# A change to a kernel

A Trainium2 kernel in Tile. Each change is traced through the code before it is run; then its result is given, and at the end why.

## The inputs

From the reference program:

~~~python
D_MODEL = 1024
BATCH = 1
SEQ = 512
DEPTH = 2
GRID_W = 64
N_HEADS = 16
HEAD_DIM = D_MODEL // N_HEADS
NA_ROWS = 8
NA_COLS = 16
NA_QCOLS = NA_COLS
NA_KCOLS = 2 * NA_COLS
GQA_KV_HEADS = 4
GQA_GROUP = N_HEADS // GQA_KV_HEADS
Q_BLOCK = 128
ROPE_THETA = 10000.0
ROPE_PAIRS = HEAD_DIM // 4
N_GROUPS = 4
EXPERTS_PER_GROUP = 8
N_EXPERTS = N_GROUPS * EXPERTS_PER_GROUP
TOP_K = 2
D_EXPERT = D_MODEL // 2
MOE_BLOCK = 128
N_MIXERS = 2
N_NA_LAYERS = (DEPTH + 1) // 2
N_GQA_LAYERS = DEPTH // 2
DEEPNORM_ALPHA = (2 * DEPTH) ** 0.25
DEEPNORM_BETA = (8 * DEPTH) ** -0.25
ADA_INIT = 0.2
LN_EPS = 1e-5
RMS_EPS = 1e-6
kernel_name = "hybrid_natten_gqa_hmoe_deepnorm"
_drawn_inputs = setup_inputs
def setup_inputs(seed: int = 0) -> dict:
    key = jax.random.key(seed)
    ks = jax.random.split(key, 20)
    f32 = jnp.float32
    D = D_MODEL
    inv = D ** -0.5
    kvd = GQA_KV_HEADS * HEAD_DIM
    def nrm(k, shape, scale):
        return jax.random.normal(k, shape, f32) * scale
    na_cols = jnp.concatenate([jnp.ones((2 * D,), f32), jnp.full((D,), DEEPNORM_BETA, f32)])
    gqa_cols = jnp.concatenate([jnp.ones((D + kvd,), f32), jnp.full((kvd,), DEEPNORM_BETA, f32)])
    return {
        "x": nrm(ks[0], (BATCH, SEQ, D), 1.0),
        "c": nrm(ks[1], (BATCH, D), 1.0),
        "ada_w": nrm(ks[2], (DEPTH, D, 6 * D), ADA_INIT * inv),
        "ada_b": nrm(ks[3], (DEPTH, 6 * D), 0.01),
        "ln_g": 1.0 + nrm(ks[4], (DEPTH, 2, D), 0.01),
        "ln_b": nrm(ks[5], (DEPTH, 2, D), 0.01),
        "na_w_qkv": nrm(ks[6], (N_NA_LAYERS, D, 3 * D), inv) * na_cols,
        "na_rpb": nrm(ks[7], (N_NA_LAYERS, N_HEADS, 2 * NA_ROWS - 1, 2 * NA_COLS - 1), 0.1),
        "na_w_o": nrm(ks[8], (N_NA_LAYERS, D, D), inv * DEEPNORM_BETA),
        "gqa_w_qkv": nrm(ks[9], (N_GQA_LAYERS, D, D + 2 * kvd), inv) * gqa_cols,
        "gqa_q_norm": 1.0 + nrm(ks[10], (N_GQA_LAYERS, HEAD_DIM), 0.01),
        "gqa_k_norm": 1.0 + nrm(ks[11], (N_GQA_LAYERS, HEAD_DIM), 0.01),
        "gqa_w_o": nrm(ks[12], (N_GQA_LAYERS, D, D), inv * DEEPNORM_BETA),
        "moe_w_group": nrm(ks[13], (DEPTH, D, N_GROUPS), inv),
        "moe_b_group": nrm(ks[14], (DEPTH, N_GROUPS), 0.01),
        "moe_w_expert": nrm(ks[15], (DEPTH, D, N_EXPERTS), inv),
        "moe_b_expert": nrm(ks[16], (DEPTH, N_EXPERTS), 0.01),
        "moe_w_gate": nrm(ks[17], (DEPTH, N_EXPERTS, D, D_EXPERT), inv),
        "moe_w_up": nrm(ks[18], (DEPTH, N_EXPERTS, D, D_EXPERT), inv),
        "moe_w_down": nrm(ks[19], (DEPTH, N_EXPERTS, D_EXPERT, D), (D_EXPERT ** -0.5) * DEEPNORM_BETA),
    }
def setup_inputs(seed=0):
    import zlib
    import numpy as np
    out = dict(_drawn_inputs(seed))
    spreads = {}
    factors = {'ada_b': 3.914,
     'na_rpb': 8.0,
     'gqa_q_norm': 26.347,
     'gqa_k_norm': 27.419,
     'moe_b_group': 6.971,
     'moe_b_expert': 6.032}
    for name, (base, spread) in spreads.items():
        noise = np.random.default_rng([zlib.crc32(name.encode()), seed]).standard_normal(out[name].shape)
        drawn = base * np.exp(spread * noise) if base else spread * noise
        out[name] = __import__('jax').numpy.asarray(drawn.astype(out[name].dtype))
    for name, factor in factors.items():
        out[name] = (out[name] * factor).astype(out[name].dtype)
    return out
~~~

## The kernel

This version passes the check below. Parts that the changes do not touch are left out, as marked.

~~~python
import numpy as np
from contextlib import ExitStack
import concourse.bass as bass
import concourse.tile as tile
from concourse import mybir
from concourse.bass import ds
F32 = mybir.dt.float32
F32R = mybir.dt.float32r
BF16 = mybir.dt.bfloat16
I32 = mybir.dt.int32
AF = mybir.ActivationFunctionType
OP = mybir.AluOpType
AX = mybir.AxisListType
PSUM = bass.MemoryType.PSUM
P = 128
D = 1024
S = 512
NT = S // P
KD = D // P
H = 16
HD = 64
E = 32
F = 512
CAP = 64
NITEM = 16
DEPTH = 2
ALPHA = (2 * DEPTH) ** 0.25
LN_EPS = 1e-5
RMS_EPS = 1e-6
BIG = 1.0e30
NWB = 5
# ... lines 32 to 39 stand in the diff
class Trunk:
    def __init__(self, ctx, tc, a, out, dbg=None):
        self.ctx, self.tc, self.nc, self.a, self.out = ctx, tc, tc.nc, a, out
        self.dbg = dbg or {}
        self.wl = []
        rest = [(0, j) for j in range(4, 12)] + [(1, j) for j in range(12)]
        take = lambda n: [rest.pop(0) for _ in range(n)]
        self.vada = [take(n) for n in VADA]
        self.qada = [take(n) for n in QADA]
        self.pada = rest
        self.wi = 0
        self.wt = {}
        self.wpos = {}
# ... lines 53 to 56 left out
    def plan(self):
        a, wl = self.a, self.wl
        def add(key, ap, dst=None):
# ... lines 60 to 74 left out
        for g in range(4):
            aq(g // 2, g % 2)
            aq(2 + g // 2, g % 2)
            if g == 0:
                for l in range(DEPTH):
                    direct(("adab", l), a["adab"][l], self.mod[l][0:NR])
# ... lines 81 to 87 left out
        for n, t in self.late:
            direct(n, bcast(a[n], [P, 36]) if n[:2] == "rb" else a[n], t)
# ... lines 90 to 173 left out
        u = pool.tile([P, n], F32, name=tag + "u", bufs=2)
        if n == 1:
            nc.vector.scalar_tensor_tensor(u, r, t, r, op0=OP.mult, op1=OP.mult)
        else:
            nc.vector.tensor_tensor(u, r, r, op=OP.mult)
            nc.vector.tensor_tensor(u, u, t, op=OP.mult)
        nc.vector.tensor_scalar(u, u, -0.5 * extra, 1.5 * extra, op0=OP.mult, op1=OP.add)
        out = r if out is None else out
        nc.vector.tensor_tensor(out, r, u, op=OP.mult)
        return out
    def mm(self, out, l, r, start, stop, **kw):
        self.nc.tensor.matmul(out, l, r, start=start, stop=stop, **kw)
    def tr(self, out, in_):
# ... lines 187 to 198 stand in the diff
        cst = ctx.enter_context(tc.tile_pool(name="cst", bufs=1))
        self.wpool = ctx.enter_context(tc.tile_pool(name="wp", bufs=NWB))
        ctx.enter_context(tc.manual_schedule(engines={mybir.EngineType.SP}))
        self.X = [cst.tile([P, D], F32, name=f"X{t}") for t in range(NT)]
        self.mod = [cst.tile([P, F], F32, name=f"mod{l}") for l in range(DEPTH)]
        self.col = [cst.tile([P, 4, KD], F32, name=f"col{l}") for l in range(DEPTH)]
        def const(name, *shape):
            return name, cst.tile([P, *shape], F32, name="c_" + name)
        self.early = [const("c", KD), const("ident", P), const("indc", NR)]
        self.late = [const("lnc", DEPTH, 4, KD), const("iota64", CAP), const("iom", E)]
        self.late += [const(f"rb{l}", 36) for l in range(DEPTH)] + [const(f"wr{l}", KD, 36) for l in range(DEPTH)]
# ... lines 210 to 215 stand in the diff
        for l in range(DEPTH):
            self.layer(l)
    def late_consts(self):
        nc, cst = self.nc, self.cst
        self.tri = cst.tile([P, P], BF16, name="trib")
        nc.gpsimd.memset(self.tri, 1.0)
        nc.gpsimd.affine_select(self.tri, self.tri, pattern=[[1, P]], compare_op=OP.is_gt, fill=0.0,
                                base=0, channel_multiplier=-1)
        self.ones = cst.tile([P, P], BF16, name="ones")
        nc.gpsimd.memset(self.ones, 1.0)
    def ada_cols(self, pool, mod, dst, js, tag):
        nc = self.nc
        pc = pool.tile([P, 4, NR], F32, name=tag)
        for i in range(4):
            self.mm(pc[:, i, :], mod[:, 128 * i:128 * i + 128], self.indc, True, True)
        for n, j, one in js:
            nc.vector.tensor_scalar(dst[:, n].rearrange("p (j i) -> p j i", j=2),
                                    pc[:, :, j:j + 2].rearrange("p i j -> p j i"), one, None, op0=OP.add)
    def row(self, ps, l, j):
        self.mm(ps, bcast(self.indc[:, j:j + 1], [P, P]), self.mod[l], True, True)
    def dve_ada(self, pool, pp, l, j, n=3):
# ... lines 237 to 242 left out
                if h == 0 and k == 0:
                    nc.vector.tensor_scalar(acc, w[:, k, :], s, None, op0=OP.mult)
                else:
                    nc.vector.scalar_tensor_tensor(acc, w[:, k, :], s, acc, op0=OP.mult, op1=OP.add)
        self.accs.append((j, acc))
        self.accl = l
        if len(self.accs) >= n or j == 11:
            self.flush(pp)
    def flush(self, pp):
        n, l = 32 * len(self.accs), self.accl
        if n:
            ps = pp.tile([P, F], F32, name="pt")
            for i, (j, acc) in enumerate(self.accs):
# ... lines 256 to 261 stand in the diff
        nc.vector.tensor_tensor(out_b, b, sc, op=OP.mult)
        nc.vector.tensor_tensor(out_b, out_b, sh, op=OP.add)
    def transp(self, k, pp, tag):
        ps = pp.tile([P, S], F32, name=tag, **({"bufs": 2} if tag == "pt" else {}))
        for t in range(NT):
            self.tr(ps[:, 128 * t:128 * t + 128], self.X[t][:, 128 * k:128 * k + 128])
        return ps
    def put_hT(self, k, ps, hH, hL, sc, sh, pool, act):
        nc = self.nc
        nc.scalar.activation(hH[:, k, :], ps, AF.Identity, scale=sc[:, k:k + 1], bias=sh[:, k:k + 1])
        f = pool.tile([P, S], F32, name="hf", bufs=2)
        if act:
            nc.scalar.activation(f, ps, AF.Identity, scale=sc[:, k:k + 1], bias=sh[:, k:k + 1])
        else:
            nc.vector.tensor_scalar(f, ps, sc[:, k:k + 1], sh[:, k:k + 1], op0=OP.mult, op1=OP.add)
        nc.vector.tensor_tensor(hL[:, k, :], f, hH[:, k, :].bitcast(F32), op=OP.subtract)
    def mixer0(self, oT, right):
# ... lines 279 to 282 left out
        with tc.tile_pool(reuse_waits="tile", name="v0", bufs=1) as vp:
            V = vp.tile([P, NT, D], F32, name="V")
            V6 = vp.tile([P, NT - 1, D], F32, name="V6")
            ht = tc.tile_pool(reuse_waits="tile", name="ht0", bufs=1, side="right")
            hp = ht.__enter__()
            hH = hp.tile([P, KD, S], F32R, name="hTH")
            hL = hp.tile([P, KD, S], F32R, name="hTL")
            with tc.tile_pool(reuse_waits="tile", name="m0", bufs=1) as pool, tc.tile_pool(reuse_waits="tile", name="m0p", bufs=1, space=PSUM) as pp:
                self.values(pool, pp, ad, hH, hL, V, V6)
            with tc.tile_pool(reuse_waits="tile", name="n0", bufs=1) as pool, tc.tile_pool(reuse_waits="tile", name="n0p", bufs=2, space=PSUM) as pp:
                def done():
                    self.flush(pp)
                    ht.__exit__(None, None, None)
# ... lines 296 to 302 stand in the diff
        self.nh, self.wh = self.slots(l, pool), pool
        hk = [(h, kh) for h in range(2) for kh in range(2)]
        w = [self.W(("wo", l, *z), True) for z in hk]
        wH, wL = {}, {}
        for z, x in zip(hk, w):
            wH[z] = pool.tile([P, 2048], F32R, name=f"w{self.nh}")
            wL[z] = self.W(("wl", l, *z), True)
            self.free.append(0)
            for k in range(4):
                c = slice(512 * k, 512 * k + 512)
                nc.scalar.activation(wH[z][:, c], x[:, c], AF.Copy)
                eng = nc.gpsimd if l or k % 2 else nc.vector
                eng.tensor_tensor(wL[z][:, c], x[:, c], wH[z][:, c].bitcast(F32), op=OP.subtract)
        return wH, wL
    def values(self, pool, pp, ad, hH, hL, V, V6):
# ... lines 318 to 320 left out
        self.Zo = self.cst.tile([P, 64], F32, name="Zo")
        nc.gpsimd.memset(self.Zo, 0.0)
        nc.gpsimd.memset(self.Zo[:, 32:33], 1.0)
        for l in range(DEPTH):
            nc.gpsimd.memset(self.mod[l], 0.0)
        csil = self.csil = self.cst.tile([P, KD], F32, name="csil")
# ... lines 327 to 334 left out
        def first(g):
# ... lines 336 to 338 left out
            for j in (j0, 2 + j0):
# ... lines 340 to 345 left out
                if j == j0:
                    for k in (2 * g, 2 * g + 1):
                        xT[k] = pool.tile([P, S], F32, name="xT", bufs=4)
                        px = self.transp(k, pp, "tx")
                        if k % 2:
                            nc.scalar.activation(xT[k], px, AF.Copy)
# ... lines 352 to 354 left out
            pc = pp.tile([P, 2, NR], F32, name="pt")
            for i in range(2):
                self.mm(pc[:, i, :], mo[:, 128 * i:128 * i + 128], self.indc, True, False)
                c0 = 256 * c + 128 * i
                self.mm(pc[:, i, :], self.mod[0][0:32, c0:c0 + 128], self.indc[0:32], False, True)
# ... lines 360 to 370 left out
        def halves(h, g):
# ... lines 372 to 374 left out
            return self.split(pool, wq["v"][:, x:x + 1024], [P, 1024], 4)
        first(0)
        first(1)
        whl = halves(0, 0)
        for h in range(2):
            acc = [pp.tile([P, S], F32, name="pj", bufs=4) for _ in range(NT)]
            for g in range(4):
                if h == 0 and 0 < g < 3:
                    first(g + 1)
                (wh, wl), whl = whl, halves(h + g // 3, (g + 1) % 4) if h + g < 4 else None
# ... lines 385 to 389 left out
            for t in range(NT):
                nc.vector.tensor_copy(V[:, t, c], acc[t])
                if t < NT - 1:
                    nc.scalar.activation(V6[0:64, t, c], acc[t][64:128], AF.Copy)
                if t:
                    nc.scalar.activation(V6[64:128, t - 1, c], acc[t][0:64], AF.Copy)
        for z in self.vada[0] + self.vada[1]:
            self.dve_ada(ad, pp, *z)
    def neighbours(self, pool, pp, ad, hH, hL, V, V6, oT, done):
        nc, a = self.nc, self.a
        wqk = {}
        def project(i):
            qk = []
            for n in range(2):
                if i % 2 == 0:
                    wqk[n] = self.W(("qk", n, i // 2)).rearrange("p (k n) -> p k n", k=KD)
                wh, wl = self.split(pool, wqk[n][:, :, 128 * (i % 2):128 * (i % 2) + 128], [P, 1024], 3)
                wh, wl = (z.rearrange("p (k n) -> p k n", k=KD) for z in (wh, wl))
                ps = pp.tile([P, S], F32, name="pj")
# ... lines 409 to 412 left out
                qk.append(pool.tile([P, S], F32, name=f"qk{n}", bufs=2))
                if n == 0:
                    nc.vector.tensor_scalar(qk[n], ps, HD ** -0.5, None, op0=OP.mult)
                else:
                    nc.scalar.activation(qk[n], ps, AF.Copy)
            return qk
        def attention(i, q, k):
# ... lines 420 to 422 left out
            for b in range(4):
# ... lines 424 to 429 left out
                pss = [pp.tile([P, 256], F32, name="ps", bufs=3) for _ in range(2)]
# ... lines 431 to 439 left out
                pt = pp.tile([P, 2, 2, P], F32, name="pt")
                for h in range(2):
                    for kt in range(2):
                        self.tr(pt[:, h, kt, :], pr[:, h, 128 * kt:128 * kt + 128])
                t = pool.tile([P, 2, 2, P], F32, name="pts", bufs=3)
                nc.scalar.activation(t, pt, AF.Copy)
                for kt in range(2):
                    for h in range(2):
                        hs = slice(128 * i + 64 * h, 128 * i + 64 * h + 64)
                        vv = (V[:, kt, hs], V6[:, kt, hs], V6[:, 1 + kt, hs], V[:, 2 + kt, hs])[b]
                        self.mm(po[64 * h:64 * h + 64, b, :], vv, t[:, h, kt, :], kt == 0, kt == 1)
            self.scaled(pool, pp, oT[i // 4][:, i % 4, :].rearrange("p (b q) -> p b q", b=4), po, rz)
        q, k = project(0)
        for i in range(8):
            if i == 7:
# ... lines 455 to 460 stand in the diff
                for z in self.qada[i]:
                    self.dve_ada(ad, pp, *z)
    def mixer1(self, st):
        nc, a, tc = self.nc, self.a, self.tc
        qv = st.enter_context(tc.tile_pool(reuse_waits="tile", name="qv1", bufs=1))
        kHL = [qv.tile([P, 4, S], F32R, name=n) for n in ("kHH", "kLL")]
        V = qv.tile([P, NT, 256], F32, name="V")
        qS = [qv.tile([P, NT, 4, P], F32R, name=f"qS{c}") for c in range(4)]
# ... lines 469 to 475 stand in the diff
                nc.gpsimd.tensor_tensor(rt[:, i], rt[:, i % 2], bcast(gn[:, i:i + 1, :], [P, NT, HD]), op=OP.mult)
            hH = pool.tile([P, KD, S], F32R, name="hTH")
            hL = pool.tile([P, KD, S], F32R, name="hTL")
# ... lines 479 to 485 stand in the diff
                wh, wl = whl[k // 4]
                c = slice(256 * (k % 4), 256 * (k % 4) + 256)
                for t in range(NT):
                    ts = slice(128 * t, 128 * t + 128)
                    po = acc[t].rearrange("p h d -> p (h d)")
                    self.mm(po, hH[:, k, ts], wh[:, c], k == 0, False)
                    self.mm(po, hH[:, k, ts], wl[:, c], False, False)
                    self.mm(po, hL[:, k, ts], wh[:, c], False, k == KD - 1)
            def proj(key):
                w = self.W(key)
                hl = [self.split(pool, w[:, 1024 * x:1024 * x + 1024], [P, 1024], 4) for x in range(2)]
                for t in range(NT):
                    ts = slice(128 * t, 128 * t + 128)
                    ps = pp.tile([P, 4, HD], F32, name="pj", bufs=4)
# ... lines 500 to 507 left out
            def rope(ps, t, which, ss):
                sq = pool.tile([P, 4, HD], F32, name="sq", bufs=1)
                nc.scalar.activation(sq, ps, AF.Square)
                nc.vector.tensor_reduce(ss[:, t, :], sq, axis=AX.X, op=OP.add)
                t1 = pool.tile([P, 4, HD], F32, name="t1", bufs=2)
                t2 = pool.tile([P, 4, HD], F32, name="t2", bufs=2)
                nc.vector.tensor_tensor(t1, ps, bcast(rt[:, 2 * which, t:t + 1, :], [P, 4, HD]), op=OP.mult)
                pv = ps.rearrange("p h (a f j) -> p h a f j", a=2, f=2)
                tv = t2.rearrange("p h (a f j) -> p h a f j", a=2, f=2)
                sv = rt[:, 2 * which + 1, t, :].rearrange("p (a f j) -> p a f j", a=2, f=2)
                for f in range(2):
                    nc.vector.tensor_tensor(tv[:, :, :, f, :], pv[:, :, :, 1 - f, :],
                                            bcast(sv[:, None, :, f, :], [P, 4, 2, 16]), op=OP.mult)
                return t1, t2
            def root(ss, extra, n, tag):
# ... lines 523 to 552 stand in the diff
                    pg = pp.tile([P, F], F32, name="pg", bufs=1)
                    self.row(pg, 0, 16 + h)
                    pb = pp.tile([P, F], F32, name="pb", bufs=1)
                    self.row(pb, 0, 18 + h)
                for t in range(2 * (c % 2), 2 * (c % 2) + 2):
# ... lines 558 to 581 stand in the diff
                rz = pool.tile([P, 4, 2], F32, name="rz", bufs=3)
                for x in range(2):
                    c = 2 * i + x
                    pT = pool.tile([P, NT, 4, P], F32, name="PT", bufs=2)
                    PT.append(pT)
                    for j in range(4):
                        ps = pp.tile([P, S], F32, name="ps", bufs=3)
                        for n in range(2):
                            self.mm(ps, qS[c][:, t, j, :], kHL[n][:, c, :], n == 0, n == 1)
                        s = pool.tile([P, 1], F32, name="st", bufs=6)
                        nc.vector.tensor_reduce(s[:, 0:1], ps, axis=AX.X, op=OP.max, negate=True)
                        pr = pool.tile([P, S], F32, name="pr", bufs=4)
                        nc.scalar.activation(pr, ps, AF.Exp, bias=s[:, 0:1], accum_out=rz[:, j, x:x + 1])
                        pt = pp.tile([P, NT, P], F32, name="pt")
                        for kt in range(NT):
                            self.tr(pt[:, kt, :], pr[:, 128 * kt:128 * kt + 128])
                        if j % 2:
                            nc.vector.tensor_copy(pT[:, :, j, :], pt)
                        else:
                            nc.scalar.activation(pT[:, :, j, :], pt, AF.Copy)
# ... lines 602 to 608 left out
                nc.scalar.activation(oH, o, AF.Copy)
                nc.gpsimd.tensor_tensor(oL, o, oH.bitcast(F32), op=OP.subtract)
        return attention
    def scaled(self, pool, pp, dst, po, rz):
# ... lines 613 to 615 left out
        nc.vector.tensor_copy(e, bcast(rz[:, :, :, None], [P, 4, 2, 64]))
        pt = pp.tile([P, 4, P], F32, name="pt")
        for j in range(4):
            self.tr(pt[:, j, :], e[:, j].rearrange("p a b -> p (a b)"))
        r = pool.tile([P, 4, P], F32, name="rzb", bufs=1)
        nc.scalar.activation(r, pt, AF.Copy)
# ... lines 622 to 624 left out
    def layer(self, l):
        nc, a, tc, X = self.nc, self.a, self.tc, self.X
        st = ExitStack()
        with ExitStack() as xs:
            rs = ExitStack()
            def right(n, bufs=1, stack=xs):
                return stack.enter_context(tc.tile_pool(reuse_waits="tile", name=f"{n}{l}", bufs=bufs, side="right"))
            if l:
                attention = self.mixer1(st)
                wh = right("wh", 4)
            else:
                ot = right("ot", 2)
                no = self.slots(l, ot)
                oT = [ot.tile([P, 2048], F32, name=f"w{no}").rearrange("p (k n) -> p k n", k=4) for _ in range(2)]
                w = self.mixer0(oT, right)
            wk = right("wk", 1, rs)
            pp = rs.enter_context(tc.tile_pool(reuse_waits="tile", name=f"wkp{l}", bufs=2, space=PSUM))
            at = st.enter_context(tc.tile_pool(reuse_waits="tile", name=f"at{l}", bufs=1)) if l else None
            g1 = wk.tile([P, D], F32, name="g1")
            for h in range(2):
# ... lines 645 to 664 stand in the diff
                for h in range(2):
                    pw = pp.tile([P, F], F32, name="pw")
                    for k in range(KD):
                        wh, wl = (z[h, k // 4][:, 512 * (k % 4):512 * (k % 4) + 512] for z in w)
                        self.mm(pw, oH[:, k, :], wh, k == 0, False)
                        self.mm(pw, oH[:, k, :], wl, False, False)
                        self.mm(pw, oL[:, k, :], wh, False, k == KD - 1)
                    c = slice(512 * h, 512 * h + 512)
                    x = X[t][:, c]
                    nc.vector.tensor_tensor(y[:, c], pw, g1[:, c], op=OP.mult)
                    nc.vector.scalar_tensor_tensor(x, x, ALPHA, y[:, c], op0=OP.mult, op1=OP.add)
                hx = wk.tile([P, KD, P], F32, name="hx", bufs=1)
                for g in range(2):
                    pt = pp.tile([P, 4, P], F32, name="pt")
                    for k in range(4):
                        self.tr(pt[:, k, :], X[t][:, 512 * g + 128 * k:512 * g + 128 * k + 128])
                    nc.scalar.activation(hx[:, 4 * g:4 * g + 4, :], pt, AF.Copy)
                pl = pp.tile([P, 36], F32, name="pt")
                for k in range(KD):
                    self.mm(pl, hx[:, k, :], wr[:, k, :], k == 0, k == KD - 1)
                mv = wk.tile([P, 2], F32, name="mv", bufs=2)
                self.stats(wk, X[t], mv)
                nm = wk.tile([P, 1], F32, name="nm", bufs=2)
                nc.vector.tensor_scalar(nm, mv[:, 0:1], -1.0, None, op0=OP.mult)
                r = self.rstd(wk, mv[:, 1:2], 1, LN_EPS, 1.0, "ln")
                nc.vector.scalar_tensor_tensor(lg, cs, nm, pl, op0=OP.mult, op1=OP.add)
                nc.vector.scalar_tensor_tensor(lg, lg, r, rb, op0=OP.mult, op1=OP.add)
                nc.vector.tensor_scalar(X[t], X[t], mv[:, 0:1], r, op0=OP.subtract, op1=OP.mult)
# ... lines 693 to 699 left out
            for t in range(NT):
                oTs.append([wk.tile([P, KD, P], F32R, name=n, bufs=b) for n, b in (("oH", 2), ("oL", 1 + l))])
# ... lines 702 to 705 left out
                else:
                    for g in range(2):
                        oH, oL = (z[:, 4 * g:4 * g + 4] for z in oTs[t])
                        o = oT[g][:, :, 128 * t:128 * t + 128]
                        nc.scalar.activation(oH, o, AF.Copy)
                        nc.vector.tensor_tensor(oL, o, oH.bitcast(F32), op=OP.subtract)
                    if t == NT - 1:
                        self.free += [no] * 2
                if t:
                    project(t - 1, lg[:, t - 1, :], *oTs[t - 1])
                    if l == 0:
                        n = len(self.pada)
                        for z in self.pada[n * (t - 1) // 2:n * t // 2]:
                            self.dve_ada(wk, pp, *z)
            if l == 0:
                self.ada_cols(pp, self.mod[1], self.col[1], ((0, 2, 1.0), (1, 0, 0.0), (2, 8, 1.0), (3, 6, 0.0)), "pt")
            else:
                st.close()
                open_wy()
            with ys, tc.tile_pool(reuse_waits="tile", name=f"hp{l}", bufs=1) as hp:
                self.free += [self.nh, 0] * 4
                zH = [hp.tile([P, D], F32R, name=f"zH{t}") for t in range(NT)]
                zL = [hp.tile([P, D], F32R, name=f"zL{t}") for t in range(NT)]
# ... lines 729 to 741 stand in the diff
                    if t < NT - 1:
                        self.router(t, wk, pp, "pt", lg[:, t, :], rt)
                    nc.scalar.activation(zH[t], X[t], AF.Copy)
                    nc.vector.tensor_tensor(zL[t], X[t], zH[t].bitcast(F32), op=OP.subtract)
                rs.close()
                self.moe(l, zH, zL, G2, rt, lg3)
                self.close_x()
    def stats(self, pool, z, mv):
        nc = self.nc
        bs = pool.tile([P, 2, 6], F32, name="bs", bufs=2)
        for h in range(2):
            nc.vector.bn_stats(bs[:, h, :], z[:, 512 * h:512 * h + 512])
        nc.vector.bn_aggr(mv, bs.rearrange("p a b -> p (a b)"))
    def scales(self, pool, rt, t0, t1):
        r, mv = rt["rs"][:, :, t0:t1], rt["mv"][:, t0:t1, :]
        self.rstd(pool, mv[:, :, 1], t1 - t0, LN_EPS, 1.0, "ln", out=r[:, 0, :])
        self.nc.vector.scalar_tensor_tensor(r[:, 1, :], mv[:, :, 0], -1.0, r[:, 0, :], op0=OP.mult, op1=OP.mult)
    def router(self, t, pool, pp, tag, lg, rt):
        nc = self.nc
        tmp = pool.tile([P, 160], F32, name="r", bufs=2) if tag == "pt" else pool.tile([P, F], F32, name="h", bufs=1)
# ... lines 762 to 778 left out
        nc.vector.tensor_tensor(le.rearrange("p (g e) -> p g e", g=4), lg[:, 4:36].rearrange("p (g e) -> p g e", g=4),
                                bcast(og[:, :, None], [P, 4, 8]), op=OP.add)
# ... lines 781 to 805 left out
        nc.scalar.activation(gt[:, :, 0:2], gate, AF.Copy)
        nc.vector.tensor_tensor(gt[:, :, 2:4], gate, gt[:, :, 0:2].bitcast(F32), op=OP.subtract)
    def counts(self, pool, pp, rt):
# ... lines 809 to 818 left out
        tot = tmp[:, 8 * E:8 * E + 1]
        nc.vector.tensor_reduce(tot, rt["nb"], axis=AX.X, op=OP.add)
        nc.vector.tensor_copy(rt["tot"], tot)
    def overflow(self, l, zH, zL, G2, rt):
        nc, a, X, tc = self.nc, self.a, rt["XR"], self.tc
        rv = nc.values_load(rt["tot"][0:1, 0:1], min_val=0, max_val=NITEM)
        with tc.If(rv > 0), tc.tile_pool(reuse_waits="tile", name=f"ov{l}", bufs=1) as pool, tc.tile_pool(reuse_waits="tile", name=f"ovp{l}", bufs=1, space=PSUM) as pp:
# ... lines 826 to 832 left out
            nc.vector.tensor_tensor(off, sh[:, 1, 32:64], rt["nb"], op=OP.subtract)
            io, ic = self.iota64, self.iom
            nc.vector.tensor_scalar(off, off, 100.0, None, op0=OP.subtract)
            c1, c2, df = (pool.tile([P, NITEM, E], F32, name=f"c{i}") for i in range(3))
            nc.vector.tensor_tensor(df, bcast(ic[:, 0:NITEM, None], [P, NITEM, E]),
                                    bcast(off[:, None, :], [P, NITEM, E]), op=OP.subtract)
            nc.vector.tensor_scalar(c1, df, 0.0, None, op0=OP.is_ge)
            nc.vector.tensor_tensor(c2, df, bcast(rt["nb"][:, None, :], [P, NITEM, E]), op=OP.is_lt)
# ... lines 841 to 845 left out
            nc.vector.tensor_tensor(c2, c1, bcast(ic[:, None, :], [P, NITEM, E]), op=OP.mult)
            ef = pool.tile([P, NITEM], F32, name="ef")
            nc.vector.tensor_reduce(ef, c2, axis=AX.X, op=OP.add)
            ei = pool.tile([P, NITEM], I32, name="ei")
            nc.vector.tensor_scalar(ei, ef, 100.0, None, op0=OP.add)
            with tc.For_i(0, rv, 1) as it:
                es = nc.sync.value_load(ei[0:1, ds(it, 1)], min_val=0, max_val=E - 1)
                cs = pool.tile([P, E], F32, name="cs")
                nc.vector.tensor_copy(cs, c1[:, ds(it, 1), :].rearrange("p a e -> p (a e)"))
                so = pool.tile([P, 1], F32, name="so")
                nc.vector.tensor_copy(so, sub[:, ds(it, 1)])
                csb = bcast(cs[:, None, :], [P, NT, E])
# ... lines 858 to 862 left out
                nc.vector.tensor_scalar(pe, pe, so, None, op0=OP.subtract)
# ... lines 864 to 866 left out
                nc.vector.tensor_tensor(oh, bcast(io[:, None, :], [P, NT, CAP]),
                                        bcast(pe[:, :, None], [P, NT, CAP]), op=OP.is_equal)
# ... lines 869 to 875 left out
                for k in range(KD):
                    nc.vector.tensor_scalar(xT[:, k, :], pg[:, k, :], rt["A2"][:, 0, k:k + 1], rt["A2"][:, 1, k:k + 1],
# ... lines 878 to 910 left out
                pt = pp.tile([CAP, NT, P], F32, name="tp")
                for t in range(NT):
                    self.tr(pt[:, t, :], oh[:, t, :].bitcast(F32))
                ot = pool.tile([CAP, NT, P], F32, name="OTo")
                nc.vector.tensor_copy(ot, pt)
# ... lines 916 to 922 left out
            nc.scalar.activation(tick, X[0][:, 0:1], AF.Copy)
# ... lines 924 to 929 left out
    def moe(self, l, zH, zL, G2, rt, lg3):
        nc, a, X, tc = self.nc, self.a, self.X, self.tc
        NQ = E // 4
        with tc.tile_pool(reuse_waits="tile", name=f"mo{l}", bufs=2) as pool, tc.tile_pool(reuse_waits="tile", name=f"mop{l}", bufs=1, space=PSUM) as pp:
# ... lines 934 to 937 left out
            def mark(q, t0, t1):
                n, r = t1 - t0, slice(t0, t1)
                nc.vector.tensor_tensor(OH[q][:, r], bcast(self.iota64[:, None, None, :], [P, n, 4, CAP]),
                                        bcast(rt["pos"][:, r, 4 * q:4 * q + 4, None], [P, n, 4, CAP]), op=OP.is_equal)
# ... lines 942 to 963 left out
            def scaled(q, k, ps):
                s, b = rt["A2"][:, 0, k:k + 1], rt["A2"][:, 1, k:k + 1]
# ... lines 966 to 969 left out
            def gather(q):
                xT[q] = pool.tile([P, KD, 256], F32, name="xT", bufs=1)
                oh = OH[q].rearrange("p t e s -> p t (e s)")
                for kk in range(KD // 2):
                    ps = pp.tile([P, 2, 256], F32, name="gc", bufs=2)
                    for k2 in range(2):
                        k = 2 * kk + k2
# ... lines 977 to 980 left out
                    for k2 in range(2):
                        scaled(q, 2 * kk + k2, ps[:, k2, :])
            def slots(q):
                oh = OH[q].rearrange("p t e s -> p t (e s)")
                for i in range(2):
# ... lines 986 to 988 left out
                    for b in range(2):
# ... lines 990 to 996 left out
                        nc.scalar.activation(OT[j][:, 2 * b:2 * b + 2], ps[:, :, 1, :], AF.Copy)
# ... lines 998 to 1020 left out
            def expert_pair(j, fill, mid):
                q, o = j // 2, 128 * (j % 2)
                gu = []
                for n in range(2):
                    g = pp.tile([P, F], F32, name=f"gu{n}")
                    gu.append(g)
                    for kh in range(2):
                        w = [self.W(("gu", l, 2 * j + i, n, kh)).rearrange("p (k n) -> p k n", k=4) for i in range(2)]
                        for k in range(4):
                            kk = 4 * kh + k
                            for i in range(2):
                                self.mm(g[64 * i:64 * i + 64], xT[q][:, kk, o + 64 * i:o + 64 * i + 64], w[i][:, k, :],
                                        kk == 0, kk == KD - 1)
                            if n and kk % 2 and fill:
# ... lines 1035 to 1041 left out
                pt = pp.tile([P, 4, P], F32, name="tp", bufs=2)
                for f in range(4):
                    self.tr(pt[:, f, :], h[:, 128 * f:128 * f + 128])
                hx = pool.tile([P, F], F32, name="hx", bufs=1).rearrange("p (f s) -> p f s", f=4)
                nc.scalar.activation(hx, pt, AF.Copy)
# ... lines 1047 to 1052 left out
                for n, (f, x) in enumerate(order):
                    if j == 2 * NQ - 1 and n == 4:
                        seed(range(NSEED[0]))
# ... lines 1056 to 1060 left out
                for x in range(2):
# ... lines 1062 to 1064 left out
                    nc.scalar.activation(YH[j][:, c], y, AF.Copy)
                    nc.vector.tensor_tensor(YL[j][:, c], y, YH[j][:, c].bitcast(F32), op=OP.subtract)
            acc, units = {}, [(h, t) for h in range(2) for t in range(NT)]
            def seed(ns):
                for n in ns:
# ... lines 1070 to 1072 left out
                    if n < NSEED[1]:
                        ins = nc.tensor.matmul(acc[h, t], self.ident, X[t][:, 512 * h:512 * h + 512], start=True, stop=False)
                        if n < NSEED[0]:
                            tc.keep_in_program_order(ins)
            def rows():
                for n in range(2):
                    for h in range(2):
                        ps = pp.tile([P, F], F32, name="tp", bufs=2)
                        self.row(ps, l, 16 + 2 * n + h)
                        nc.scalar.activation(rt["out"][:, n, 512 * h:512 * h + 512], ps, AF.Copy)
# ... lines 1083 to 1108 left out
            seed(range(NSEED[0], 5))
            bs = pool.tile([P, NT, 2, 6], F32, name="bs", bufs=1)
            for n, (h, t) in enumerate(units):
# ... lines 1112 to 1114 left out
                for m, y in ((0, YH), (1, YL)):
                    self.mm(acc[h, t], OT[j][:, t, :], y[j][:, c], n >= NSEED[1] and m == 0, m == 1)
                xr = rt["XR"][t][:, c]
                if n < NSEED[1]:
                    nc.vector.bn_stats(bs[:, t, h, :], acc[h, t])
                    nc.scalar.activation(xr, acc[h, t], AF.Copy)
# ... lines 1121 to 1130 left out
    def finish(self, l, t, h, src, rt):
        nc = self.nc
        r, mu, nm = rt["rs"][:, 0, t:t + 1], rt["mv"][:, t, 0:1], rt["rs"][:, 1, t:t + 1]
        c = slice(512 * h, 512 * h + 512)
        x = self.X[t][:, c]
        if l == DEPTH - 1 or t % 2:
            nc.scalar.activation(x, src, AF.Identity, scale=r, bias=nm)
        else:
            nc.vector.tensor_scalar(x, src, mu, r, op0=OP.subtract, op1=OP.mult)
        if l == DEPTH - 1:
            eng = nc.gpsimd if (h, t) in GFIN else nc.vector
            eng.tensor_tensor(x, x, rt["out"][:, 0, c], op=OP.mult)
            eng.tensor_tensor(x, x, rt["out"][:, 1, c], op=OP.add)
# ... lines 1144 to 1147 left out
def _layout(i):
# ... lines 1149 to 1152 left out
    perm = (np.arange(S) % 8) * 64 + np.arange(S) // 8
# ... lines 1154 to 1160 left out
    o["lnc"] = c_(ln.reshape(DEPTH, 4, KD, P).transpose(3, 0, 1, 2))
# ... lines 1162 to 1165 left out
    rc = r0 // HD
# ... lines 1167 to 1172 left out
    swap = np.arange(HD).reshape(2, 2, 16)[:, ::-1].reshape(-1)
    gq, gk = g("gqa_q_norm")[0], g("gqa_k_norm")[0]
    o["gain"] = c_(np.stack([gq, gq[swap], gk, gk[swap]]))
    for l in range(DEPTH):
        wr = np.concatenate([g("moe_w_group")[l], g("moe_w_expert")[l]], 1)
        o[f"wr{l}"] = c_(wr.reshape(KD, P, 36).transpose(1, 0, 2))
        o[f"rb{l}"] = c_(np.concatenate([g("moe_b_group")[l], g("moe_b_expert")[l]])[None])
# ... lines 1180 to 1201 left out
    pos = np.stack([np.arange(S) % 8, np.arange(S) // 8], -1).astype(f)
    inv = (f(10000.0) ** (-np.arange(16, dtype=f) / f(16))).astype(f)
    ang = pos[:, :, None] * inv
    cs, sn = np.cos(ang), np.sin(ang)
    ct = np.stack([cs, cs], 2).reshape(S, HD)
    st = np.stack([-sn, sn], 2).reshape(S, HD)
    o["rope"] = c_(np.stack([ct, st]).reshape(2, NT, P, HD).transpose(2, 0, 1, 3).astype(f))
    return o
def kernel(**inputs):
# ... lines 1211 to 1215 left out
    aps = {k[3:]: nc.dram_tensor(k, v.shape, mybir.dt.from_np(v.dtype), kind="ExternalInput").ap()
# ... lines 1217 to 1221 left out
    got = np.asarray(r.results[0]["out_0"]).reshape(S, D)
    perm = (np.arange(S) % 8) * 64 + np.arange(S) // 8
    res = np.empty((1, S, D), np.float32)
    res[0, perm] = got
    return res
~~~

## The check

Each version is built for the chip and then run in the instruction-level simulator with its race detector on. The run must end, and the outputs must be finite and agree with the reference within bounds. A version can fail by a data race, a semaphore race, a deadlock, NaN or inf, wrong values, a read of memory that it has not written, or a refusal by the build. The simulator fills memory that was never written with NaN and refuses most reads of bytes that still belong to an earlier tile. Tile gives a tile its slot at its first write; tiles of one tag take their slots in the order in which the code first writes them, while other ready work may be reordered; a deadlock over slots is found when the kernel is built. The race detector takes semaphore waits and drains, with what follows from them, as order. Queue order serves between TensorE's matmuls and transposes, except in the row-tile case below; on another engine it does not order a compute instruction's write after an earlier compute instruction's read, whatever the distance. It also counts as data races, when nothing orders them, two engines on one PSUM bank and 32-partition quadrant, reads included; two matmuls from different row tiles of one tiling mode into one bank and quadrant; and two Pool instructions in which different Q7 cores both read or both write the same 16 partitions, the cores being counted from each operand's start partition. A wait on an engine's compute instruction covers its earlier compute instructions. Most reads of SBUF or PSUM bytes last written under another tensor's name are refused, padding included.

## Change 1, to the kernel above

~~~diff
--- before.py
+++ after.py
@@ -32,8 +32,10 @@
 NWY = (3, 4)
 NR = 20
 VADA = (1, 2)
-NSEED = (3, 6)
+NSEED = (2, 4)
 GFIN = ((0, 1), (0, 3), (1, 1))
+QPOST = 1
+RW0 = 5
 QADA = (2, 2, 2, 2, 2, 2, 2, 0)
 def bcast(ap, shape):
     return ap.to_broadcast(shape)
@@ -187,12 +189,12 @@
         self.nc.tensor.transpose(out, in_, self.ident)
     def act_table(self, name):
         self.tc.keep_in_program_order(self.nc.scalar.preload_act_table_set(name))
-    def split(self, pool, src, shape, bufs):
+    def split(self, pool, src, shape, bufs, eng=None):
         nc = self.nc
         h = pool.tile(list(shape), F32R, name="wh", bufs=bufs)
         lo = pool.tile(list(shape), F32R, name="wl", bufs=bufs)
         nc.scalar.activation(h, src, AF.Copy)
-        nc.gpsimd.tensor_tensor(lo, src, h.bitcast(F32), op=OP.subtract)
+        (eng or nc.gpsimd).tensor_tensor(lo, src, h.bitcast(F32), op=OP.subtract)
         return h, lo
     def run(self):
         tc, nc, ctx, a = self.tc, self.nc, self.ctx, self.a
@@ -210,6 +212,7 @@
         self.cT, self.ident, self.indc = (t for _, t in self.early)
         self.lnc, self.iota64, self.iom = (t for _, t in self.late[:3])
         self.rb, self.wr = [t for _, t in self.late[3:5]], [t for _, t in self.late[5:7]]
+        self.rw = [cst.tile([P, *z], F32, name=n) for n, *z in (("A2", 2, KD), ("rbs", 36), ("cs", 36))]
         self.plan()
         self.act_table("natural_log_exp_and_others")
         self.cst = cst
@@ -256,6 +259,19 @@
                 self.mm(ps[32 * i:32 * i + 32], self.Zo[:, 32 - j:64 - j], acc, True, True, tile_position=(0, 32 * i))
             self.nc.vector.tensor_tensor(self.mod[l][0:n], self.mod[l][0:n], ps[0:n], op=OP.add)
         self.accs = []
+    def router_weights(self, l, pp):
+        nc = self.nc
+        (A2, rb, cs), wr = self.rw, self.wr[l]
+        self.fold_cols(A2[:, 0], A2[:, 1], self.lnc[:, l, 0], self.lnc[:, l, 1], self.col[l][:, 2], self.col[l][:, 3])
+        ps = pp.tile([P, 36], F32, name="pt")
+        for k in range(KD):
+            self.mm(ps, bcast(A2[:, 1, k:k + 1], [P, P]), wr[:, k, :], k == 0, k == KD - 1)
+        nc.vector.tensor_tensor(rb, ps, self.rb[l], op=OP.add)
+        nc.vector.tensor_tensor(wr, wr, bcast(A2[:, 0, :, None], [P, KD, 36]), op=OP.mult)
+        ps = pp.tile([P, 36], F32, name="pt")
+        for k in range(KD):
+            self.mm(ps, bcast(self.Zo[:, 32:33], [P, P]), wr[:, k, :], k == 0, k == KD - 1)
+        nc.scalar.activation(cs, ps, AF.Copy)
     def fold_cols(self, out_s, out_b, g, b, sc, sh):
         nc = self.nc
         nc.vector.tensor_tensor(out_s, g, sc, op=OP.mult)
@@ -296,7 +312,6 @@
                     ads.close()
                 self.neighbours(pool, pp, ad, hH, hL, V, V6, oT, done)
                 w = self.split_wo(0, right("wh", 4))
-                self.ada_cols(pp, self.mod[0], self.col[0], ((2, 8, 1.0), (3, 6, 0.0)), "pt")
         return w
     def split_wo(self, l, pool):
         nc = self.nc
@@ -455,6 +470,9 @@
                 for z in self.qada[i]:
                     self.dve_ada(ad, pp, *z)
                 done()
+            if i == RW0:
+                self.ada_cols(pp, self.mod[0], self.col[0], ((2, 8, 1.0), (3, 6, 0.0)), "pt")
+                self.router_weights(0, pp)
             attention(i, q, k)
             if i < 7:
                 q, k = project(i + 1)
@@ -469,7 +487,7 @@
         with tc.tile_pool(reuse_waits="tile", name="m1", bufs=1) as pool, tc.tile_pool(reuse_waits="tile", name="m1p", bufs=2, space=PSUM) as pp:
             rt = pool.tile([P, 4, NT, HD], F32, name="rt")
             nc.gpsimd.dma_start(rt[:, 0:2], a["rope"])
-            gn = pool.tile([P, 4, HD], F32, name="gn")
+            gn = pool.tile([P, 4, HD], F32, name="kk", bufs=6)
             for i in range(4):
                 nc.gpsimd.dma_start(gn[:, i, :], bcast(a["gain"][i:i + 1], [P, HD]))
             for i in (2, 3, 0, 1):
@@ -479,7 +497,7 @@
             c1 = pool.tile([P, 2, KD], F32, name="c1")
             self.fold_cols(c1[:, 0], c1[:, 1], self.lnc[:, 0, 2], self.lnc[:, 0, 3], self.col[1][:, 0], self.col[1][:, 1])
             w = self.W(("kv", 0))
-            whl = [self.split(pool, w[:, 1024 * x:1024 * x + 1024], [P, 1024], 4) for x in range(2)]
+            whl = [self.split(pool, w[:, 1024 * x:1024 * x + 1024], [P, 1024], 4, (nc.vector, None)[x]) for x in range(2)]
             acc = [pp.tile([P, 4, HD], F32, name="pj", bufs=4) for t in range(NT)]
             for k in range(KD):
                 self.put_hT(k, self.transp(k, pp, "pt"), hH, hL, c1[:, 0], c1[:, 1], pool, True)
@@ -523,30 +541,45 @@
                 v = pool.tile([P, n * 4], F32, name="v" + tag, bufs=2)
                 nc.vector.tensor_scalar(v, ss, 1.0 / HD, None, op0=OP.mult)
                 return self.rstd(pool, v, n * 4, RMS_EPS, extra, tag).rearrange("p (a b) -> p a b", a=n)
-            ss = pool.tile([P, NT, 4], F32, name="ss", bufs=2)
+            ks = pool.tile([P, NT, 4], F32, name="ss", bufs=2)
             kk = {}
             for t, ps in enumerate(acc):
-                t1, t2 = rope(ps, t, 1, ss)
-                kk[t] = pool.tile([P, 4, HD], F32, name="kk", bufs=4)
+                t1, t2 = rope(ps, t, 1, ks)
+                kk[t] = pool.tile([P, 4, HD], F32, name="kk", bufs=6)
                 nc.vector.tensor_tensor(kk[t], t1, t2, op=OP.add)
-            r = root(ss.rearrange("p a b -> p (a b)"), 1.0, NT, "rs")
-            for t in range(NT):
-                nc.vector.tensor_tensor(kk[t], kk[t], bcast(r[:, t, :, None], [P, 4, HD]), op=OP.mult)
-                kd = pool.tile([P, 2, 4, 2, HD], F32R, name="kd", bufs=1)
-                for d in range(2):
-                    nc.scalar.activation(kd[:, 0, :, d, :], kk[t], AF.Copy)
-                nc.vector.tensor_tensor(kd[:, 1, :, 0, :], kk[t], kd[:, 0, :, 0, :].bitcast(F32), op=OP.subtract)
-                nc.gpsimd.tensor_tensor(kd[:, 1, :, 1, :], kk[t], kd[:, 0, :, 1, :].bitcast(F32), op=OP.subtract)
-                for n in range(2):
+            def keys():
+                r = root(ks.rearrange("p a b -> p (a b)"), 1.0, NT, "rs")
+                for t in range(NT):
+                    nc.vector.tensor_tensor(kk[t], kk[t], bcast(r[:, t, :, None], [P, 4, HD]), op=OP.mult)
+                    kd = pool.tile([P, 2, 4, 2, HD], F32R, name="kd", bufs=1)
+                    for d in range(2):
+                        nc.scalar.activation(kd[:, 0, :, d, :], kk[t], AF.Copy)
+                    nc.vector.tensor_tensor(kd[:, 1, :, 0, :], kk[t], kd[:, 0, :, 0, :].bitcast(F32), op=OP.subtract)
+                    nc.gpsimd.tensor_tensor(kd[:, 1, :, 1, :], kk[t], kd[:, 0, :, 1, :].bitcast(F32), op=OP.subtract)
+                    for n in range(2):
+                        pt = pp.tile([P, 4, P], F32, name="pt")
+                        for h in range(4):
+                            self.tr(pt[:, h, :], kd[:, n, h].bitcast(F32))
+                        if n:
+                            nc.vector.tensor_copy(kHL[n][:, :, 128 * t:128 * t + 128], pt)
+                        else:
+                            nc.scalar.activation(kHL[n][:, :, 128 * t:128 * t + 128], pt, AF.Copy)
+            def queries(c, qq, ss):
+                if c < 3:
+                    r = root(ss.rearrange("p a b -> p (a b)"), HD ** -0.5, NT, "rs")
+                for t in range(NT):
+                    rr = r[:, t, :] if c < 3 else root(ss[:, t, :], HD ** -0.5, 1, "rt")[:, 0, :]
+                    nc.vector.tensor_tensor(qq[t], qq[t], bcast(rr[:, :, None], [P, 4, HD]), op=OP.mult)
+                    qd = pool.tile([P, S], F32R, name="hf", bufs=2).rearrange("p (h n d) -> p h n d", h=4, n=2)
+                    nc.scalar.activation(qd[:, :, 0, :], qq[t], AF.Copy)
+                    nc.vector.tensor_tensor(qd[:, :, 1, :], qq[t], qd[:, :, 0, :].bitcast(F32), op=OP.subtract)
                     pt = pp.tile([P, 4, P], F32, name="pt")
                     for h in range(4):
-                        self.tr(pt[:, h, :], kd[:, n, h].bitcast(F32))
-                    if n:
-                        nc.vector.tensor_copy(kHL[n][:, :, 128 * t:128 * t + 128], pt)
-                    else:
-                        nc.scalar.activation(kHL[n][:, :, 128 * t:128 * t + 128], pt, AF.Copy)
+                        self.tr(pt[:, h, :], qd[:, h].bitcast(F32))
+                    nc.scalar.activation(qS[c][:, t], pt, AF.Copy)
             for t, ps in proj(("kv", 1)):
                 nc.scalar.activation(V[:, t, :], ps, AF.Copy)
+            post = keys
             for c in range(4):
                 h = c // 2
                 if c % 2 == 0:
@@ -558,24 +591,16 @@
                     x = self.X[t][:, 512 * h:512 * h + 512]
                     nc.vector.tensor_tensor(x, x, pg, op=OP.mult)
                     nc.vector.tensor_tensor(x, x, pb, op=OP.add)
-                ss = pool.tile([P, NT, 4], F32, name="ss", bufs=2)
-                qq = {}
+                ss, qq = pool.tile([P, NT, 4], F32, name="ss", bufs=2), {}
                 for t, ps in proj(("q1", c)):
                     t1, t2 = rope(ps, t, 0, ss)
-                    qq[t] = pool.tile([P, 4, HD], F32, name="kk", bufs=4)
+                    qq[t] = pool.tile([P, 4, HD], F32, name="kk", bufs=6)
                     nc.vector.tensor_tensor(qq[t], t1, t2, op=OP.add)
-                if c < 3:
-                    r = root(ss.rearrange("p a b -> p (a b)"), HD ** -0.5, NT, "rs")
-                for t in range(NT):
-                    rr = r[:, t, :] if c < 3 else root(ss[:, t, :], HD ** -0.5, 1, "rt")[:, 0, :]
-                    nc.vector.tensor_tensor(qq[t], qq[t], bcast(rr[:, :, None], [P, 4, HD]), op=OP.mult)
-                    qd = pool.tile([P, 4, 2, HD], F32R, name="qd", bufs=2)
-                    nc.scalar.activation(qd[:, :, 0, :], qq[t], AF.Copy)
-                    nc.vector.tensor_tensor(qd[:, :, 1, :], qq[t], qd[:, :, 0, :].bitcast(F32), op=OP.subtract)
-                    pt = pp.tile([P, 4, P], F32, name="pt")
-                    for h in range(4):
-                        self.tr(pt[:, h, :], qd[:, h].bitcast(F32))
-                    nc.scalar.activation(qS[c][:, t], pt, AF.Copy)
+                    if t == QPOST:
+                        post()
+                post = lambda c=c, qq=qq, ss=ss: queries(c, qq, ss)
+            self.router_weights(1, pp)
+            post()
         def attention(t, pool, pp, oT):
             for i in range(2):
                 PT = []
@@ -645,20 +670,7 @@
                 ps = pp.tile([P, F], F32, name="pw")
                 self.row(ps, l, 4 + h)
                 nc.vector.tensor_scalar(g1[:, 512 * h:512 * h + 512], ps, 1.0, None, op0=OP.add)
-            A2 = wk.tile([P, 2, KD], F32, name="A2")
-            self.fold_cols(A2[:, 0], A2[:, 1], self.lnc[:, l, 0], self.lnc[:, l, 1], self.col[l][:, 2], self.col[l][:, 3])
-            wr = wk.tile([P, KD, 36], F32, name="wrs")
-            nc.vector.tensor_tensor(wr, self.wr[l], bcast(A2[:, 0, :, None], [P, KD, 36]), op=OP.mult)
-            rb = wk.tile([P, 36], F32, name="rbs")
-            ps = pp.tile([P, 36], F32, name="pt")
-            for k in range(KD):
-                self.mm(ps, bcast(A2[:, 1, k:k + 1], [P, P]), self.wr[l][:, k, :], k == 0, k == KD - 1)
-            nc.vector.tensor_tensor(rb, ps, self.rb[l], op=OP.add)
-            cs = wk.tile([P, 36], F32, name="cs")
-            ps = pp.tile([P, 36], F32, name="pt")
-            for k in range(KD):
-                self.mm(ps, bcast(self.Zo[:, 32:33], [P, P]), wr[:, k, :], k == 0, k == KD - 1)
-            nc.scalar.activation(cs, ps, AF.Copy)
+            (A2, rb, cs), wr = self.rw, self.wr[l]
             lg = wk.tile([P, NT, 36], F32, name="lg")
             def project(t, lg, oH, oL):
                 y = wk.tile([P, D], F32, name="hx", bufs=1)
@@ -729,13 +741,12 @@
                 G2 = hp.tile([P, D], F32, name="G2")
                 rt = {"pos": hp.tile([P, NT, E], F32, name="pos"), "gate": hp.tile([P, NT, E], F32, name="gate"),
                       "cnt": hp.tile([P, E], F32, name="cnt"), "nb": hp.tile([P, E], F32, name="nb"),
-                      "tot": hp.tile([P, 1], I32, name="tot"), "A2": hp.tile([P, 2, KD], F32, name="A2x"),
+                      "tot": hp.tile([P, 1], I32, name="tot"), "A2": A2,
                       "mv": hp.tile([P, NT, 2], F32, name="mvx"), "rs": hp.tile([P, 2, NT], F32, name="rsx"), "M": hp.tile([P, NT, E], BF16, name="Mb"), "gt": hp.tile([P, 3 * P], F32R, name="gt")}
                 if l == DEPTH - 1:
                     rt["out"] = hp.tile([P, 2, D], F32, name="rows")
                 nc.scalar.activation(rt["gt"][:, 2 * P:], self.ident, AF.Copy)
                 lg3 = hp.tile([P, 36], F32, name="lg3")
-                nc.vector.tensor_copy(rt["A2"], A2)
                 for t in range(NT):
                     if t == 0:
                         project(NT - 1, lg3, *oTs[NT - 1])
~~~

### Trace

**Step 1. The hunks.**
- a. `NSEED` goes (3,6) to (2,4); new `QPOST = 1`, `RW0 = 5`.
- b. `split` takes `eng` for the subtract.
- c. `self.rw`: `A2` [P,2,8], `rbs`, `cs` [P,36] move to pool `cst`.
- d. New `router_weights`: writes those three, scales `self.wr[l]` in place, two PSUM tiles of tag `pt`.
- e. `ada_cols` for `col[0]` rows 2, 3 leaves the end of `mixer0`.
- f. It and `router_weights(0, pp)` run in `neighbours` at `i == 5`.
- g. `gn` joins tag `kk`, `bufs=6`.
- h. The first `("kv", 0)` split subtracts on VectorE.
- i. `keys()` and `queries()` become deferred; `kk` 4 to 6 slots; key sums become `ks`, tag `ss`, `bufs=2`; `qd` joins tag `hf`.
- j. `post()` is called at `t == QPOST` of the next chunk; `router_weights(1, pp)`, then the last `post()`.
- k. The router set-up leaves `layer`.
- l. `rt["A2"]` is `A2` itself; the copy goes.

**Step 2. Is `mod[0]` complete when `ada_cols` reads it at `i == 5`?**
`rest` begins (0,4)..(0,11), then (1,0)..(1,11). `vada` takes (0,4), then (0,5),(0,6): three accumulators, so `flush` fires. `qada[0]` = (0,7),(0,8); `qada[1]` = (0,9),(0,10), flush at (0,9); `qada[2]` = (0,11),(1,0), flush on `j == 11` with (0,10),(0,11).
`qada[2]` is traced at the end of trip `i = 2`, three trips before `RW0`. `ada_cols` uses columns `j:j+2` for j = 8 and 6, so rows 8, 9, 6, 7, all flushed by trip 1. The matmul reads all of `mod[0]`, which `values` memsets. `ada_cols` precedes `router_weights(0)`, which reads `col[0][:, 2]` and `[:, 3]`. Closed.

**Step 3. Tag `kk` with six slots.**
Writes in code order, 1024 B each:
- `gn` takes slot 1; its last readers are the four GpSimd multiplies into `rt`, which `rope` needs anyway.
- `kk[0..3]` take four more; five used, `gn` frees early.
- c = 0: `qq[0]`, `qq[1]` are written before `keys()`. Live: four keys plus two = 6. `qq[1]` takes `gn`'s slot.
- `keys()` releases `kk[0..3]`; `qq[2]`, `qq[3]` take two of them.
- c = 1: four old `qq` plus `qq[0]`, `qq[1]` = 6, then `queries(0)` releases four. c = 2 and c = 3 repeat this.
- After c = 3, four live, released by the last `post()`.

`post()` stands after the write at t = 1, so the peak is 4 + (QPOST + 1) = 6 = `bufs`. No write waits on a reader traced later.

**Step 4. Tag `ss` with two slots.**
`ks` is slot A; `ss` of c = 0 is slot B, first written at t = 0. `keys()` reads `ks` in `root` at t = 1 of c = 0. `ss` of c = 1 needs A: already released. `queries(0)` reads B at t = 1 of c = 1, before c = 2 needs it. For c = 3, `queries(2)` has its own `ss` through the lambda defaults `c=c, qq=qq, ss=ss`. `post` is reassigned only after the `t` loop, so each reader sees all four `t` written. Two suffice.

**Step 5. Do `keys` or `queries` wait on the suspended `proj`?**
`post()` runs with the generator paused at t = 1. It uses `pt`, `kd`, `hf`, `vrs`, and no `pj`, `wh`, `wl` or weight slot. `acc`'s four `pj` tiles are released by `rope`, which is not deferred. `pt` has two slots and each tile is read at once. `pg`/`pb` are read in the `x` updates ahead of each chunk's `proj`, in the odd chunk too, and no `post()` reads them. No cycle forms. `V` now precedes `keys()` and shares no data with it.

**Step 6. `qd` under tag `hf`.**
[P,512] float32r, 2048 B, the size of `put_hT`'s `hf`, same `bufs=2`. View h=4, n=2, d=64 = 512. ScalarE writes `qd[:, :, 0, :]`, VectorE `qd[:, :, 1, :]`; the transposes read `qd[:, h]`, 128 elements, both halves written under this tile. The old `hf` tiles are released by the `hL` subtracts. A float32 and a float32r tile share the tag; `w{self.nh}` tags show both dtypes too, and the build's view of it is not printed. `gn` is fully written by four DMAs before its reads.

**Step 7. In-place scaling of `wr`.**
Order in `router_weights`: eight matmuls read unscaled `wr` with `A2[:, 1]`; `rb` = `ps` + `self.rb[l]`; `wr *= A2[:, 0]`; eight matmuls give the column sums `cs`. The values match the removed block. The VectorE write after TensorE's reads is a tracked dependency on one tile, so Tile places a wait. Each layer is scaled once: 0 at `i == 5`, 1 in `mixer1`. `wr`, `rb`, `lnc` are late loads; the lines that time them are left out. `self.plan()` runs before the layers, and the new read stands after five attention trips. This is the one open point.

**Step 8. Shared `A2`, `rb`, `cs` across layers.**
Layer 0 reads `rb`, `cs` in `project` and `A2` in `moe` and `overflow`. `router_weights(1)` rewrites them in `mixer1`, traced after `layer(0)` ends. `col[1]` rows 2, 3 are written by `ada_cols` in layer 0's body. The writes follow the reads on the same tiles, so waits cover them. The removed copy existed because `wk` closes at `rs.close()`; `cst` stays open, so `rt["A2"]` holds valid bytes. The removed block's reads of `lnc`, `col[l]`, `wr[l]`, `rb[l]` and `Zo` now stand in `router_weights`, where Tile tracks them again.

**Step 9. PSUM and space.**
`router_weights` uses tag `pt`, already in `n0p` and `m1p` (`transp` gives `bufs=2`, the pool default). `m1p`: `pj` 4 + `pt` 2 + `pg` 1 + `pb` 1 = 8 banks, unchanged. Each group opens with `start` at k = 0 in a tile of its own, [P,36] fp32. SBUF in `m1`: `kk` +2048, `gn` −1024, `qd` −4096. `cst` grows by 64 + 144 + 144 = 352 B before padding, for the whole kernel; `wk` and `hp` shrink. The total cannot be formed.

**Step 10. VectorE split.**
It reads SBUF `src` and `h`, both from partition 0, and writes float32r, as the `hL` subtract does. `x = 1` passes `None` and stays on GpSimd. Legal.

**Step 11. `NSEED` = (2,4).**
`seed(range(2))` early, then `seed(range(2, 5))`: the constant 5 exceeds `NSEED[1]` = 4. Inside `seed`, the identity matmul is guarded by `n < NSEED[1]`, so units 0..3 are seeded and unit 4 only gets its `acc`. In the unit loop, `start` is `n >= NSEED[1] and m == 0`: units 0..3 accumulate on the seed, units 4..7 open with `start`. The evacuation branches on the same `n < NSEED[1]`. The allocation lines and the other branch are left out; that branch served units 6, 7 before. Fewer tiles are held early, which eases banks.

**Step 12. Weighing.**
No printed line gives a fault. The riskiest new access is the write of `qq[1]` in tag `kk` while four older tiles are live; `bufs=6` and `if t == QPOST: post()` close it with no slot to spare. Residual risk lies in unseen lines: late-load timing, the 352 B in `cst`, and unit 4 of `seed`. The version is expected to pass.

Verdict before the run: it passes the check (chance of passing: 77 in 100).

### Result

The version passed the check.

## Why change 1 passed

A near version read memory that it had not written, or went out of bounds:

~~~text
RuntimeError: Attempt to read data for sbuf tensor ss_6677 (id: 878) accessed memory that's potentially conflicting with
  - w1_5695 (line 161, 
~~~

From that version to this one:

~~~diff
--- before.py
+++ after.py
@@ -542,12 +542,12 @@
                 nc.vector.tensor_scalar(v, ss, 1.0 / HD, None, op0=OP.mult)
                 return self.rstd(pool, v, n * 4, RMS_EPS, extra, tag).rearrange("p (a b) -> p a b", a=n)
-            ss = pool.tile([P, NT, 4], F32, name="ss", bufs=2)
+            ks = pool.tile([P, NT, 4], F32, name="ss", bufs=2)
             kk = {}
             for t, ps in enumerate(acc):
-                t1, t2 = rope(ps, t, 1, ss)
+                t1, t2 = rope(ps, t, 1, ks)
                 kk[t] = pool.tile([P, 4, HD], F32, name="kk", bufs=6)
                 nc.vector.tensor_tensor(kk[t], t1, t2, op=OP.add)
             def keys():
-                r = root(ss.rearrange("p a b -> p (a b)"), 1.0, NT, "rs")
+                r = root(ks.rearrange("p a b -> p (a b)"), 1.0, NT, "rs")
                 for t in range(NT):
                     nc.vector.tensor_tensor(kk[t], kk[t], bcast(r[:, t, :, None], [P, 4, HD]), op=OP.mult)
~~~

The fragile place is the deferral of `keys()`. It is defined after the key loop but runs through `if t == QPOST: post()` inside chunk c = 0, after `ss, qq = pool.tile([P, NT, 4], F32, name="ss", bufs=2), {}` has rebound the name `ss`. The deciding rule comes from the code: a nested function looks up an enclosing name when it runs, not when it is defined.

In the near version `keys()` read `root(ss.rearrange(...))`, so it got the query tile of c = 0. At t = 1 `rope` has written `ss[:, 0, :]` and `ss[:, 1, :]`, 8 of 16 columns. `root` reads all 16, and the other 8 had not been written under that tile. The message refuses a read of `ss_6677` as conflicting with `w1_5695`, likely the earlier tile whose bytes still lay there; it is cut short and shows no instruction.

This version names the key sums `ks`. Nothing rebinds it, `rope(ps, t, 1, ks)` fills all four rows, and `keys()` reads `ks`. The queries get the same protection from the defaults in `lambda c=c, qq=qq, ss=ss`. In the kernel before the change the key block ran inline, ahead of the rebinding.

On a chip the near version would likely scale the keys from query sums and stale bytes (not run).

The trace in hindsight. Step 4 decided it: it followed `ks` into `keys()` and the lambda defaults into `queries`, though it argued from slots and never stated that the rename escapes the rebinding of `ss`. Step 3's peak of 6 holds.

One detail is false. Step 8 says layer 0 reads "`rb`, `cs` in `project`" and `A2` in `moe` and `overflow`, which holds; Step 7's "the one open point" does not, since Steps 6, 9 and 11 also left points open, three more.

Steps 2, 5, 7 and 11 rested partly on left-out lines. The pass settles, for build and simulator, late-load timing, the 352 B in `cst`, the mixed dtypes under `hf`, and unit 4 of `seed`.

To carry over. When a block is turned into a function that is called later, check every enclosing name it reads for a rebinding between definition and call, and count which rows of the tile then bound have been written. A distinct name or a default argument fixes the binding.
